# A change to a kernel

A Trainium2 kernel in raw Bass. Each change is traced through the code before it is run; then its result is given, and at the end why.

## The inputs

From the reference program:

~~~python
D_MODEL = 1024
BATCH = 1
SEQ = 2048
DEPTH = 1
CHUNK = 64
MEM_LEN = 256
D_CONV = 3 * D_MODEL // 8
CONV_K = 31
D_POOL = 3 * D_MODEL // 8
POOL_WINDOWS = (2, 4, 8, 16)
N_POOL_GROUPS = len(POOL_WINDOWS)
POOL_GROUP = D_POOL // N_POOL_GROUPS
D_MEM = D_MODEL - D_CONV - D_POOL
N_MEM_HEADS = 4
MEM_HEAD_DIM = D_MEM // N_MEM_HEADS
D_MIX = D_CONV + D_POOL + D_MEM
D_IN = 2 * D_CONV + D_POOL + D_MEM
D_FF = 11 * D_MODEL // 4
FFN_K = 3
LN_EPS = 1e-5
DEEPNORM_ALPHA = (2.0 * DEPTH) ** 0.25
DEEPNORM_BETA = (8.0 * DEPTH) ** -0.25
kernel_name = "hybrid_conv_pool_memxattn_deepnorm_encoder"
_drawn_inputs = setup_inputs
def setup_inputs(seed: int = 0) -> dict:
    key = jax.random.key(seed)
    ks = jax.random.split(key, 24)
    f32 = jnp.float32
    nrm = lambda k, shape, s: jax.random.normal(k, shape, f32) * s
    L = DEPTH
    return {
        "x": nrm(ks[0], (BATCH, SEQ, D_MODEL), 1.0),
        "mem": nrm(ks[1], (BATCH, MEM_LEN, D_MODEL), 1.0),
        "ln0_g": 1.0 + nrm(ks[2], (D_MODEL,), 0.02),
        "ln0_b": nrm(ks[3], (D_MODEL,), 0.02),
        "w_in": nrm(ks[4], (L, D_MODEL, D_IN), D_MODEL ** -0.5),
        "conv_w": nrm(ks[5], (L, CONV_K, D_CONV), CONV_K ** -0.5),
        "conv_b": nrm(ks[6], (L, D_CONV), 0.02),
        "conv_ln_g": 1.0 + nrm(ks[7], (L, D_CONV), 0.02),
        "conv_ln_b": nrm(ks[8], (L, D_CONV), 0.02),
        "pool_w": nrm(ks[9], (L, N_POOL_GROUPS, POOL_GROUP, POOL_GROUP), POOL_GROUP ** -0.5),
        "pool_scale": 1.0 + nrm(ks[10], (L, D_POOL), 0.1),
        "w_mk": nrm(ks[11], (L, D_MODEL, D_MEM), D_MODEL ** -0.5),
        "w_mv": nrm(ks[12], (L, D_MODEL, D_MEM), D_MODEL ** -0.5 * DEEPNORM_BETA),
        "w_out": nrm(ks[13], (L, D_MIX, D_MODEL), D_MIX ** -0.5 * DEEPNORM_BETA),
        "ln1_g": 1.0 + nrm(ks[14], (L, D_MODEL), 0.02),
        "ln1_b": nrm(ks[15], (L, D_MODEL), 0.02),
        "w_up": nrm(ks[16], (L, D_MODEL, 2 * D_FF), D_MODEL ** -0.5),
        "ffn_conv_w": nrm(ks[17], (L, FFN_K, 2 * D_FF), FFN_K ** -0.5),
        "ffn_conv_b": nrm(ks[18], (L, 2 * D_FF), 0.02),
        "w_down": nrm(ks[19], (L, D_FF, D_MODEL), D_FF ** -0.5 * DEEPNORM_BETA),
        "ln2_g": 1.0 + nrm(ks[20], (L, D_MODEL), 0.02),
        "ln2_b": nrm(ks[21], (L, D_MODEL), 0.02),
    }
def setup_inputs(seed=0):
    import zlib
    import numpy as np
    out = dict(_drawn_inputs(seed))
    spreads = {}
    factors = {'mem': 3.846,
     'ln0_g': 2.669,
     'ln0_b': 2.992,
     'conv_b': 7.414,
     'conv_ln_g': 40.429,
     'conv_ln_b': 44.094,
     'w_mk': 4.455,
     'w_mv': 3.731,
     'ln1_g': 2.757,
     'ln1_b': 2.748,
     'ffn_conv_b': 6.926,
     'ln2_g': 8.744,
     'ln2_b': 8.128}
    for name, (base, spread) in spreads.items():
        noise = np.random.default_rng([zlib.crc32(name.encode()), seed]).standard_normal(out[name].shape)
        drawn = base * np.exp(spread * noise) if base else spread * noise
        out[name] = __import__('jax').numpy.asarray(drawn.astype(out[name].dtype))
    for name, factor in factors.items():
        out[name] = (out[name] * factor).astype(out[name].dtype)
    return out
~~~

## The kernel

This version passes the check below. Parts that the changes do not touch are left out, as marked.

~~~python
import concourse.bass as bass
from concourse import mybir
from contextlib import ExitStack
F32 = mybir.dt.float32
F32R = mybir.dt.float32r
ACT = mybir.ActivationFunctionType
ALU = mybir.AluOpType
AX = mybir.AxisListType
P = 128
D = 1024
SEQ = 2048
KT = D // P
D_CONV = D_POOL = 3 * D // 8
CONV_K = 31
POOL_WINDOWS = (2, 4, 8, 16)
POOL_GROUP = D_POOL // len(POOL_WINDOWS)
HEADS = 4
D_MEM = D - D_CONV - D_POOL
HEAD_DIM = D_MEM // HEADS
MEM = 256
D_IN = 2 * D_CONV + D_POOL + D_MEM
D_FF = 11 * D // 4
FFB = D_FF // P
CT = D_CONV // P
QT = D_MEM // P
JT = D_IN // P
ALPHA = 2.0 ** 0.25
EPS = 1e-5
SCALE = HEAD_DIM ** -0.5
def exact_parts(hi_w, lo_w, hi_x, lo_x):
    return ((hi_w, hi_x), (hi_w, lo_x), (lo_w, hi_x))
def build_identity(nc, pool, ident, sem):
    pool.memset(ident[:, :], 0.0).then_inc(sem, 1)
    pool.wait_ge(sem, 1)
    pool.affine_select(out=ident[:, :], in_=ident[:, :], compare_op=ALU.not_equal, fill=1.0, base=0,
                       pattern=[[-1, P]], channel_multiplier=1).then_inc(sem, 1)
def rstd_on_pool(pool, st, half, step):
    n = step[1]
    pool.tensor_tensor(st[:, 13:14], st[:, 13:14], half[:, 1:2], ALU.add).then_inc(step[0], 1)
    pool.wait_ge(step[0], n + 1)
    pool.tensor_tensor(st[:, 14:15], st[:, 13:14], half[:, 0:1], ALU.pow).then_inc(step[0], 1)
    pool.wait_ge(step[0], n + 2)
    step[1] = n + 2
    return pool.tensor_scalar(st[:, 15:16], st[:, 12:13], st[:, 14:15], -1.0, ALU.mult, ALU.mult)
POOL_ROWS = []
for _g, _w in enumerate(POOL_WINDOWS):
    _c = _g * POOL_GROUP
    while _c < (_g + 1) * POOL_GROUP:
        _p = _c % P
        _n = min((_g + 1) * POOL_GROUP - _c, P - _p, {0: 128, 32: 32, 64: 64, 96: 32}[_p])
        POOL_ROWS.append((_c // P, _p, _n, _w))
        _c += _n
def input_phase(nc, a, x0_d, mix_d):
    CH = 512
    NCH = SEQ // CH
    TT = CH // P
    HALO = CONV_K - 1
    PH = max(POOL_WINDOWS)
    DT = CT - 1
    RING = 4
    GATE_AT, LOW_AT = 9, 12
    with ExitStack() as ctx:
        sb = lambda n, s, d=F32: ctx.enter_context(nc.sbuf_tensor(n, s, d))
        sem = lambda n: ctx.enter_context(nc.semaphore(n))
        w_hi = sb("win_hi", [P, KT, D_IN], F32R)
        w_lo = sb("win_lo", [P, KT, D_IN], F32R)
        xt_hi = sb("x0t_hi", [P, KT, CH], F32R)
        xt_lo = sb("x0t_lo", [P, KT, CH], F32R)
        xs = sb("x_in", [P, 2, D])
        x0 = sb("x0", [P, TT, D])
        glu = sb("glu", [P, DT, HALO + CH])
        glt_hi = sb("glu_last_hi", [P, HALO + CH], F32R)
        glt_lo = sb("glu_last_lo", [P, HALO + CH], F32R)
        diag = sb("tap_diag", [P, RING, 2, P], F32R)
        cwt_hi = sb("tap_hi", [P, CONV_K], F32R)
        cwt_lo = sb("tap_lo", [P, CONV_K])
        vg = sb("val_gate", [P, 2, CT, PH + CH])
        cp = sb("conv_pool", [P, 2, CT * CH])
        pin = sb("pool_in", [P, CT, PH + CH])
        qb = sb("q_out", [P, QT, CH])
        g_b = sb("ln0_gb", [P, 2, D])
        cw = sb("conv_w", [P, CT, CONV_K])
        cb = sb("conv_b", [P, CT])
        ident = sb("ident0", [P, P])
        half = sb("rstd_consts0", [P, 2])
        st = sb("ln0_stats", [P, TT, 16])
        rc = sb("pool_recip", [P, CT, PH])
        rw = sb("pool_recip_full", [P, CT, PH])
        ptmp = sb("pool_head", [P, CT, PH])
# ... lines 90 to 96 stand in the diff
        win_hi = sem("win_hi_done")
        win_lo = sem("win_lo_done")
        ln_stats = sem("ln0_stats_done")
        ln_var = sem("ln0_var")
        half_ok = sem("half0_ok")
        pchain = sem("pool_chain0")
        x0_norm = sem("x0_norm_done")
        x0_ready = sem("x0_ready")
        x0_stored = [sem(f"x0_stored{i}") for i in range(TT)]
        tp_ready = sem("x0t_psum")
        hi_done = sem("x0t_hi_done")
        lo_done = sem("x0t_lo_done")
        proj = sem("proj_done")
        evac = sem("proj_evac")
        conv_done = sem("conv_done")
        taps_hi = sem("taps_hi_done")
        taps_lo = sem("taps_lo_done")
        diag_ready = sem("diag_ready")
        last_gated = sem("glu_last_done")
        glt_hi_done = sem("glu_last_hi_done")
        glt_lo_done = sem("glu_last_lo_done")
        halo_hi = sem("halo_hi_done")
        tap_mm = sem("tap_mm_done")
        last_conv = sem("last_conv_done")
        pool_done = sem("pool_done")
        conv_stored = sem("conv_stored")
        pool_stored = sem("pool_stored")
        last_stored = sem("last_conv_stored")
        q_stored = sem("q_stored")
        chain = sem("dve_chain0")
        block = ctx.enter_context(nc.Block())
        order = [v for t in range(CT) for v in (t, CT + t)] + list(range(2 * CT, JT))
        def load_x(sp, c, u):
            if not (isinstance(c, int) and c * TT + u < 2):
                sp.wait_ge(x0_norm, c * TT + u - 1)
            sp.dma_start(xs[:, u % 2, :], a["x"][bass.ds(c * CH + u * P, P), :]).then_inc(x_loaded[u % 2], 16)
        def store_x0(sp, c, u):
            sp.wait_ge(x0_ready, c * TT + u + 1)
            sp.dma_start(x0_d[bass.ds(c * CH + u * P, P), :], x0[:, u, :]).then_inc(x0_stored[u], 16)
        def store_mix(sp, c):
            at = c * CH if isinstance(c, int) else sp.snap(c * CH)
            def rows(r, n):
                return mix_d[r:r + n * P, bass.ds(at, CH)].rearrange("(t p) s -> p t s", p=P)
            sp.wait_ge(conv_done, DT * (c + 1))
            sp.dma_start(rows(0, DT), cp[:, 0, 0:DT * CH].rearrange("p (t s) -> p t s", t=DT)).then_inc(conv_stored, 16)
            sp.wait_ge(evac, JT * (c + 1))
            sp.dma_start(rows(D_CONV + D_POOL, QT), qb[:, :, :]).then_inc(q_stored, 16)
            sp.wait_ge(pool_done, c + 1)
# ... lines 145 to 164 stand in the diff
            load_x(sp, 1, 1)
            def around(c, more):
                load_x(sp, c + 1, 2)
                load_x(sp, c + 1, 3)
                for u in range(TT):
                    store_x0(sp, c + 1, u)
                if more:
                    load_x(sp, c + 2, 0)
                    load_x(sp, c + 2, 1)
                store_mix(sp, c)
            with sp.Fori(0, NCH - 2) as c:
                around(c, True)
            around(NCH - 2, False)
            store_mix(sp, NCH - 1)
            for s in x0_stored + [conv_stored, pool_stored, q_stored, last_stored]:
                sp.wait_ge(s, 16 * NCH)
        @block.gpsimd
        def _(pool):
            build_identity(nc, pool, ident, ident_ok)
# ... lines 184 to 195 stand in the diff
                u, b = n // 2, n % 2
                if b == 0:
                    pe.wait_ge(x0_ready, c * TT + u + 1)
                if n >= 2:
                    pe.wait_ge(lo_done, c * 2 * TT + n - 1)
                for i in range(4):
                    k = 4 * b + i
                    last = pe.transpose(tp[:, b, i * P:(i + 1) * P], x0[:, u, k * P:(k + 1) * P], ident[:, :])
                last.then_inc(tp_ready, 1)
            def last_tile_conv(c, k):
                if k == 0:
                    pe.wait_ge(glt_lo_done, c + 1)
                    pe.wait_ge(evac, c * JT + 6)
                pe.wait_ge(diag_ready, c * CONV_K + k + 1)
                d_hi, d_lo = diag[:, k % RING, 0, :], diag[:, k % RING, 1, :]
                for i, (w, x) in enumerate(exact_parts(d_hi, d_lo, glt_hi[:, k:k + CH], glt_lo[:, k:k + CH])):
                    last = pe.matmul(wb[:, 5, :], w, x, start=(k == 0 and i == 0), stop=(k == CONV_K - 1 and i == 2))
                last.then_inc(tap_mm, 1)
            def project(c):
                pe.wait_ge(lo_done, 2 * TT * (c + 1))
                pe.wait_ge(win_lo, KT)
                for n, j in enumerate(order):
                    if n == 5:
                        pe.wait_ge(last_conv, c)
                    if n >= 6:
                        pe.wait_ge(evac, c * JT + n - 5)
                    cols = slice(j * P, (j + 1) * P)
                    for k in range(KT):
                        pairs = exact_parts(w_hi[:, k, cols], w_lo[:, k, cols], xt_hi[:, k, :], xt_lo[:, k, :])
                        for i, (w, x) in enumerate(pairs):
                            last = pe.matmul(wb[:, n % 6, :], w, x, start=(k == 0 and i == 0), stop=(k == KT - 1 and i == 2))
                    last.then_inc(proj, 1)
            pe.wait_ge(ident_ok, 2)
            for n in range(2 * TT):
                turn(0, n)
            with pe.Fori(0, NCH - 1) as c:
                project(c)
                for n in range(2 * TT):
                    turn(c + 1, n)
                    for k in range(4 * n, min(4 * n + 4, CONV_K)):
                        last_tile_conv(c, k)
            project(NCH - 1)
            for k in range(CONV_K):
                last_tile_conv(NCH - 1, k)
        @block.scalar
        def _(act):
            def norm(c, u):
                act.wait_ge(ln_stats, c * TT + u + 1)
                if not isinstance(c, int):
                    act.wait_ge(x0_stored[u], 16 * c)
                    act.wait_ge(tp_ready, 2 * TT * c)
                act.activation(x0[:, u, :], xs[:, u % 2, :], ACT.Identity, bias=st[:, u, 15:16], scale=st[:, u, 14:15]).then_inc(x0_norm, 1)
            def split_hi(c, n):
                u, b = n // 2, n % 2
                act.wait_ge(tp_ready, 2 * TT * c + n + 1)
                act.activation(xt_hi[:, 4 * b:4 * b + 4, u * P:(u + 1) * P], tp[:, b, :].rearrange("p (k t) -> p k t", k=4), ACT.Copy).then_inc(hi_done, 1)
            def evacuate(c):
                act.wait_ge(pool_done, c)
                for n, j in enumerate(order):
                    if n == 2 * CT:
                        last_tile_hi(c)
                    act.wait_ge(proj, c * JT + n + 1)
                    src = wb[:, n % 6, :]
                    if j < CT:
                        ins = act.activation(vg[:, 0, j, 0:CH], src, ACT.Copy)
                    elif j < 2 * CT:
                        ins = act.activation(vg[:, 1, j - CT, 0:CH], src, ACT.Sigmoid)
                    elif j < 3 * CT:
                        ins = act.activation(pin[:, j - 2 * CT, PH:PH + CH], src, ACT.Copy)
                    else:
                        act.wait_ge(q_stored, 16 * c)
                        ins = act.activation(qb[:, j - 3 * CT, :], src, ACT.Copy)
                    ins.then_inc(evac, 1)
            def tap_matrix(c, k):
                if k < RING:
                    act.wait_ge(tap_mm, c * CONV_K)
                else:
                    act.wait_ge(tap_mm, c * CONV_K + k - RING + 1)
                act.activation(diag[:, k % RING, 0, :], ident[:, :], ACT.Copy, scale=cwt_hi[:, k:k + 1].bitcast(F32))
                act.activation(diag[:, k % RING, 1, :], ident[:, :], ACT.Copy, scale=cwt_lo[:, k:k + 1]).then_inc(diag_ready, 1)
            def last_tile_hi(c):
                act.wait_ge(last_gated, c + 1)
                act.wait_ge(halo_hi, c + 1)
                act.activation(glt_hi[:, HALO:HALO + CH], vg[:, 0, DT, 0:CH], ACT.Copy).then_inc(glt_hi_done, 1)
            def last_tile_out(c):
                act.wait_ge(tap_mm, (c + 1) * CONV_K)
# ... lines 282 to 294 stand in the diff
            act.wait_ge(ident_ok, 2)
            with act.Fori(0, NCH - 1) as c:
                for u in range(TT):
                    norm(c + 1, u)
                evacuate(c)
                for k in range(RING):
                    tap_matrix(c, k)
                for n in range(2 * TT):
                    split_hi(c + 1, n)
                    for k in range(RING + 4 * n, min(RING + 4 * n + 4, CONV_K)):
                        tap_matrix(c, k)
                last_tile_out(c)
            evacuate(NCH - 1)
            for k in range(CONV_K):
                tap_matrix(NCH - 1, k)
            last_tile_out(NCH - 1)
        @block.vector
        def _(dve):
            made = [0]
            def link(ins):
                made[0] += 1
                ins.then_inc(chain, 1)
                dve.wait_ge(chain, made[0])
            def reset():
                dve.sem_clear(chain)
                made[0] = 0
            def stats(c, u):
                dve.wait_ge(x_loaded[u % 2], 16 * (c * (TT // 2) + u // 2 + 1))
                dve.bn_stats(st[:, u, 0:6], xs[:, u % 2, 0:512])
                link(dve.bn_stats(st[:, u, 6:12], xs[:, u % 2, 512:1024]))
                dve.bn_aggr(st[:, u, 12:14], st[:, u, 0:12]).then_inc(ln_var, 1)
            def affine(c, u):
                dve.wait_ge(x0_norm, c * TT + u + 1)
                link(dve.tensor_tensor(x0[:, u, :], x0[:, u, :], g_b[:, 0, :], ALU.mult))
                dve.tensor_tensor(x0[:, u, :], x0[:, u, :], g_b[:, 1, :], ALU.add).then_inc(x0_ready, 1)
            def layer_norm(c):
                stats(c, 0)
                for u in range(1, TT):
                    stats(c, u)
                    affine(c, u - 1)
                affine(c, TT - 1)
            def split_lo(c, n):
                u, b = n // 2, n % 2
                dve.wait_ge(hi_done, 2 * TT * c + n + 1)
                part = (slice(None), slice(4 * b, 4 * b + 4), slice(u * P, (u + 1) * P))
                dve.tensor_tensor(xt_lo[part], tp[:, b, :].rearrange("p (k t) -> p k t", k=4), xt_hi[part].bitcast(F32), ALU.subtract).then_inc(lo_done, 1)
            conv_of = lambda t: cp[:, 0, t * CH:(t + 1) * CH]
            def gate(c, t):
                dve.wait_ge(evac, c * JT + 2 * t + 2)
                link(dve.tensor_tensor(glu[:, t, HALO:HALO + CH], vg[:, 0, t, 0:CH], vg[:, 1, t, 0:CH], ALU.mult))
            def last_tile_gate(c):
                dve.wait_ge(evac, c * JT + 2 * CT)
                dve.tensor_tensor(vg[:, 0, DT, 0:CH], vg[:, 0, DT, 0:CH], vg[:, 1, DT, 0:CH], ALU.mult).then_inc(last_gated, 1)
            def last_tile_lo(c):
                dve.wait_ge(glt_hi_done, c + 1)
                dve.tensor_tensor(glt_lo[:, HALO:HALO + CH], vg[:, 0, DT, 0:CH], glt_hi[:, HALO:HALO + CH].bitcast(F32), ALU.subtract).then_inc(glt_lo_done, 1)
            def conv(c):
                done = [0] * DT
                for k in range(CONV_K):
                    if k == GATE_AT:
                        last_tile_gate(c)
                    if k == LOW_AT:
                        last_tile_lo(c)
                    for t in range(DT):
                        src = glu[:, t, k:k + CH]
                        if k == 0:
                            ins = dve.tensor_scalar(conv_of(t), src, cw[:, t, 0:1], cb[:, t:t + 1], ALU.mult, ALU.add)
                        else:
                            dve.wait_ge(chain, done[t])
                            ins = dve.scalar_tensor_tensor(out=conv_of(t), in0=src, scalar=cw[:, t, k:k + 1], in1=conv_of(t), op0=ALU.mult, op1=ALU.add)
                        if k < CONV_K - 1:
                            made[0] += 1
                            done[t] = made[0]
                            ins.then_inc(chain, 1)
                        else:
                            ins.then_inc(conv_done, 1)
            sums = (vg[:, 0, :, :], vg[:, 1, :, :])
            part = lambda x, t0, lo, hi: x[:, t0:CT, lo:hi]
            def pool_level(c, lvl):
# ... lines 374 to 379 stand in the diff
                src = pin[:, :, :] if lvl == 0 else sums[(lvl - 1) % 2]
                dst = sums[lvl % 2]
                link(dve.tensor_tensor(part(dst, t0, w - 1, L), part(src, t0, w - 1, L), part(src, t0, w - 1 - shift, L - shift), ALU.add))
                for t, p, n, ww in POOL_ROWS:
                    if ww != w:
                        continue
                    r = slice(p, p + n)
                    dve.tensor_tensor(ptmp[r, t, :], dst[r, t, PH:2 * PH], rc[r, t, :], ALU.mult)
                    last = dve.scalar_tensor_tensor(out=cp[r, 1, t * CH + PH:(t + 1) * CH], in0=dst[r, t, 2 * PH:], scalar=1.0 / w,
                                                    in1=pin[r, t, 2 * PH:], op0=ALU.mult, op1=ALU.subtract)
                return last
            def pool_end(last):
                link(last)
                link(dve.tensor_copy(rc[:, :, :], rw[:, :, :]))
                dve.tensor_tensor(cp[:, 1, :].rearrange("p (t s) -> p t s", t=CT)[:, :, 0:PH], ptmp[:, :, :], pin[:, :, PH:2 * PH], ALU.subtract).then_inc(pool_done, 1)
                link(dve.tensor_copy(pin[:, :, 0:PH], pin[:, :, CH:CH + PH]))
            def convs(c):
                dve.wait_ge(conv_stored, 16 * c)
                for t in range(DT):
                    gate(c, t)
                conv(c)
# ... lines 401 to 422 stand in the diff
            dve.wait_ge(win_lo, KT)
            reset()
            with dve.Fori(0, NCH - 1) as c:
                layer_norm(c + 1)
                convs(c)
                for lvl in range(len(POOL_WINDOWS)):
                    split_lo(c + 1, 2 * lvl)
                    split_lo(c + 1, 2 * lvl + 1)
                    last = pool_level(c, lvl)
                pool_end(last)
                dve.wait_ge(tap_mm, CONV_K * (c + 1))
                link(dve.tensor_copy(glt_lo[:, 0:HALO], glt_lo[:, CH:CH + HALO].bitcast(F32)))
                dve.wait_ge(chain, made[0])
                reset()
            convs(NCH - 1)
            for lvl in range(len(POOL_WINDOWS)):
                last = pool_level(NCH - 1, lvl)
            pool_end(last)
def mixing_phase(nc, a, x0_d, mix_d, x1_d):
    CH = 256
    NCH = SEQ // CH
    TT = CH // P
    MT = MEM // P
    with ExitStack() as ctx:
        sb = lambda n, s, d=F32: ctx.enter_context(nc.sbuf_tensor(n, s, d))
        sem = lambda n: ctx.enter_context(nc.semaphore(n))
        wo_hi = sb("wout_hi", [P, KT, D], F32R)
        wo_lo = sb("wout_lo", [P, KT, D], F32R)
        mx_hi = sb("mix_hi", [P, 2, KT, CH], F32R)
        mx_lo = sb("mix_lo", [P, 2, KT, CH], F32R)
        pt_hi = sb("probT_hi", [P, HEADS * MT, CH], F32R)
        pt_lo = sb("probT_lo", [P, HEADS * MT, CH], F32R)
        q_hi = sb("q_hi", [P, QT, CH], F32R)
        q_lo = sb("q_lo", [P, QT, CH], F32R)
        kt_hi = sb("keysT_hi", [P, QT, 2, MEM], F32R)
        kt_lo = sb("keysT_lo", [P, QT, 2, MEM], F32R)
        v_hi = sb("values_hi", [P, MT, HEADS, P], F32R)
        v_lo = sb("values_lo", [P, MT, HEADS, P], F32R)
        mc = sb("mix_in", [P, 2, KT, CH])
        prob = sb("probs", [P, TT, HEADS * MEM])
        xr = sb("x0_in", [P, 2, D])
        r1 = sb("x1_out", [P, 2, D])
        g_b = sb("ln1_gb", [P, 2, D])
        csq = sb("conv_sq", [P, CT, CH])
        csum = sb("conv_sum", [P, 2, CH])
        crs = sb("conv_rstd", [P, CH])
        eps = sb("eps", [P, 1])
        cln = sb("conv_ln", [P, 2, CT])
        psc = sb("pool_scale", [P, CT])
        ones = sb("channel_mean", [P, P])
        ident = sb("ident1", [P, P])
        half = sb("rstd_consts1", [P, 2])
        st = sb("ln1_stats", [P, 2, 16])
        sm = sb("softmax_stats", [P, TT, 4 * HEADS])
        ps_s = ctx.enter_context(nc.psum_tensor("scores_ps", [P, 2, 512], F32))
        ps_t = ctx.enter_context(nc.psum_tensor("probT_ps", [P, 2, 512], F32))
        ps_o = ctx.enter_context(nc.psum_tensor("attn_ps", [P, 512], F32))
        ps_m = ctx.enter_context(nc.psum_tensor("moment_ps", [P, 512], F32))
        ps_y = ctx.enter_context(nc.psum_tensor("y_ps", [P, 2, 512], F32))
        consts = sem("consts1")
        ident_ok = sem("ident1_ok")
        land = [sem(f"prep_loaded{i}") for i in range(6)]
        prep_hi = sem("prep_hi")
        prep_lo = sem("prep_lo")
        prep_zero = sem("prep_zero")
        prep_mm = sem("prep_mm")
        prep_ev = sem("prep_evac")
        kv_lo = sem("kv_lo_done")
        wo_land = [sem(f"wout_loaded{i}") for i in range(2)]
        wo_h = sem("wout_hi_done")
        wo_l = sem("wout_lo_done")
        fold_mm = sem("pool_fold_mm")
        fold_hi = sem("pool_fold_hi")
# ... lines 496 to 564 left out
        def _(sp):
# ... lines 566 to 577 left out
            for k in range(KT):
# ... lines 579 to 599 left out
            with sp.Fori(1, NCH // 2 - 1) as h:
# ... lines 601 to 610 left out
        def _(pool):
# ... lines 612 to 616 left out
            with pool.Fori(0, NCH) as c:
# ... lines 618 to 623 left out
        def _(pe):
# ... lines 625 to 661 left out
            def project(c, s, n):
# ... lines 663 to 670 left out
                for k in range(KT):
                    for i, (w, x) in enumerate(exact_parts(mx_hi[:, s, k, tok], mx_lo[:, s, k, tok], wo_hi[:, k, cols], wo_lo[:, k, cols])):
                        last = pe.matmul(ps_y[:, b, :], w, x, start=(k == 0 and i == 0), stop=(k == KT - 1 and i == 2))
# ... lines 674 to 676 left out
            for t in range(QT):
                for k in range(KT):
                    cols = slice(t * P, (t + 1) * P)
                    for i, (w, x) in enumerate(exact_parts(wk_hi[:, k, cols], wk_lo[:, k, cols], memT_hi[:, k, :], memT_lo[:, k, :])):
                        last = pe.matmul(ps_s[:, t, 0:MEM], w, x, start=(k == 0 and i == 0), stop=(k == KT - 1 and i == 2))
                last.then_inc(prep_mm, 1)
            for t in range(MT):
                for k in range(KT):
                    cols = slice(t * P, (t + 1) * P)
                    for i, (w, x) in enumerate(exact_parts(memT_hi[:, k, cols], memT_lo[:, k, cols], wv_hi[:, k, :], wv_lo[:, k, :])):
                        last = pe.matmul(ps_t[:, t, 0:D_MEM], w, x, start=(k == 0 and i == 0), stop=(k == KT - 1 and i == 2))
                last.then_inc(prep_mm, 1)
            pe.wait_ge(prep_lo, 4)
            pe.wait_ge(wo_l, KT)
# ... lines 691 to 722 left out
            with pe.Fori(1, NCH // 2) as h:
# ... lines 724 to 728 left out
        def _(act):
            def query_hi(c, s):
                act.wait_ge(mc_loaded[s], 16 * (c // 2 + 1) if isinstance(c, int) else 8 * (c - s) + 16)
                act.wait_ge(s_ready, c * TT)
                act.activation(q_hi[:, :, :], mc[:, s, 2 * CT:KT, :], ACT.Copy).then_inc(q_h, 1)
            def pooled_hi(c, s):
                if not (isinstance(c, int) and c < 2):
                    act.wait_ge(y_ready, (c - 1) * 2 * TT)
                act.activation(mx_hi[:, s, CT:2 * CT, :], mc[:, s, CT:2 * CT, :], ACT.Copy).then_inc(p_h, 1)
# ... lines 738 to 751 left out
            def swish(c, s):
# ... lines 753 to 757 left out
                act.activation(mx_hi[:, s, 0:CT, :], csq[:, :, :], ACT.Copy).then_inc(c_hi, 1)
            def turned_hi(c, u):
                for b in range(2):
# ... lines 761 to 763 left out
                    act.activation(pt_hi[:, 4 * b:4 * b + 4, u * P:(u + 1) * P], ps_t[:, b, :].rearrange("p (k t) -> p k t", k=4), ACT.Copy).then_inc(t_hi, 1)
            def attn_hi(c, s):
                act.wait_ge(o_ready, c + 1)
                act.activation(mx_hi[:, s, 2 * CT:KT, :], ps_o[:, :].rearrange("p (t s) -> p t s", t=QT), ACT.Copy).then_inc(o_hi, 1)
# ... lines 768 to 771 left out
            act.activation(memT_hi, r_memT, ACT.Copy).then_inc(prep_hi, 1)
            act.wait_ge(land[1], 16)
            act.activation(wk_hi, r_wk, ACT.Copy).then_inc(prep_hi, 1)
            act.wait_ge(land[2], 16)
            act.activation(wv_hi, r_wv, ACT.Copy).then_inc(prep_hi, 1)
            for k in range(KT):
                act.wait_ge(wo_land[k % 2], 16 * (k // 2 + 1))
                act.activation(wo_hi[:, k, :], r1[:, k % 2, :], ACT.Copy).then_inc(wo_h, 1)
            act.wait_ge(prep_zero, 6)
            for t in range(QT):
                act.wait_ge(prep_mm, t + 1)
                for h in range(2):
                    r = slice(h * HEAD_DIM, (h + 1) * HEAD_DIM)
                    last = act.activation(kt_hi[r, t, h, :], ps_s[r, t, 0:MEM], ACT.Copy)
                last.then_inc(prep_ev, 1)
            for t in range(MT):
                act.wait_ge(prep_mm, QT + t + 1)
                for h in range(HEADS):
                    o = (h % 2) * HEAD_DIM
                    last = act.activation(v_hi[:, t, h, o:o + HEAD_DIM], ps_t[:, t, h * HEAD_DIM:(h + 1) * HEAD_DIM], ACT.Copy)
                last.then_inc(prep_ev, 1)
            act.wait_ge(prep_zero, 7)
            act.activation(pw_hi, r_pw, ACT.Copy).then_inc(prep_hi, 1)
            for n in range(2 * CT):
# ... lines 796 to 798 left out
                act.activation(wo_hi[:, CT + ci, b * 512:(b + 1) * 512], src, ACT.Copy).then_inc(fold_hi, 1)
# ... lines 800 to 819 left out
            with act.Fori(1, NCH // 2 - 1) as h:
# ... lines 821 to 828 left out
        def _(dve):
            made = [0]
            def link(ins):
                made[0] += 1
                ins.then_inc(chain, 1)
                dve.wait_ge(chain, made[0])
# ... lines 835 to 837 left out
            def query_lo(c, s):
                dve.wait_ge(q_h, c + 1)
                dve.tensor_tensor(q_lo[:, :, :], mc[:, s, 2 * CT:KT, :], q_hi[:, :, :].bitcast(F32), ALU.subtract).then_inc(q_l, 1)
                link(dve.tensor_tensor(csum[:, 0, :], mc[:, s, 0, :], mc[:, s, 1, :], ALU.add))
                dve.tensor_tensor(csum[:, 0, :], csum[:, 0, :], mc[:, s, 2, :], ALU.add).then_inc(c_sum, 1)
            def pooled_lo(c, s):
                dve.wait_ge(p_h, c + 1)
                dve.tensor_tensor(mx_lo[:, s, CT:2 * CT, :], mc[:, s, CT:2 * CT, :], mx_hi[:, s, CT:2 * CT, :].bitcast(F32), ALU.subtract).then_inc(p_l, 1)
            def maxima(c, u):
                dve.wait_ge(s_ready, c * TT + u + 1)
                link(dve.tensor_reduce(sm[:, u, 0:HEADS], ps_s[:, :, :].rearrange("p t (h m) -> p (t h) m", m=MEM), AX.X, ALU.max))
                dve.tensor_scalar(sm[:, u, HEADS:2 * HEADS], sm[:, u, 0:HEADS], -SCALE, None, ALU.mult).then_inc(s_max, 1)
            def normalise(c, u):
                dve.wait_ge(s_exp, c * TT + u + 1)
                link(dve.reciprocal(sm[:, u, 3 * HEADS:4 * HEADS], sm[:, u, 2 * HEADS:3 * HEADS]))
# ... lines 853 to 856 left out
            def deviations(c, s):
                dve.wait_ge(c_mean, c + 1)
                mean = ps_m[:, 0:CH].rearrange("p (o s) -> p o s", o=1).to_broadcast((P, CT, CH))
                dve.tensor_tensor(mc[:, s, 0:CT, :], mc[:, s, 0:CT, :], mean, ALU.subtract).then_inc(c_dev, 1)
            def square_sum(c):
                dve.wait_ge(c_sq, c + 1)
                link(dve.tensor_tensor(csum[:, 1, :], csq[:, 0, :], csq[:, 1, :], ALU.add))
                dve.tensor_tensor(csum[:, 1, :], csum[:, 1, :], csq[:, 2, :], ALU.add).then_inc(c_sum2, 1)
            def scale_conv(c, s):
                dve.wait_ge(c_std, c + 1)
                link(dve.reciprocal(crs[:, :], crs[:, :]))
                rstd = crs[:, :].rearrange("p (o s) -> p o s", o=1).to_broadcast((P, CT, CH))
                dve.tensor_tensor(mc[:, s, 0:CT, :], mc[:, s, 0:CT, :], rstd, ALU.mult).then_inc(c_scl, 1)
            def conv_lo(c, s):
                dve.wait_ge(c_hi, c + 1)
                dve.tensor_tensor(mx_lo[:, s, 0:CT, :], csq[:, :, :], mx_hi[:, s, 0:CT, :].bitcast(F32), ALU.subtract).then_inc(c_lo, 1)
            def turned_lo(c, u):
                for b in range(2):
                    dve.wait_ge(t_hi, 2 * (c * TT + u) + b + 1)
                    part = (slice(None), slice(4 * b, 4 * b + 4), slice(u * P, (u + 1) * P))
                    dve.tensor_tensor(pt_lo[part], ps_t[:, b, :].rearrange("p (k t) -> p k t", k=4), pt_hi[part].bitcast(F32), ALU.subtract).then_inc(t_lo, 1)
            def attn_lo(c, s):
                dve.wait_ge(o_hi, c + 1)
                dve.tensor_tensor(mx_lo[:, s, 2 * CT:KT, :], ps_o[:, :].rearrange("p (t s) -> p t s", t=QT), mx_hi[:, s, 2 * CT:KT, :].bitcast(F32), ALU.subtract).then_inc(o_lo, 1)
# ... lines 881 to 888 left out
            def statistics(c, u):
                dve.wait_ge(y_used, 2 * (c * TT + u) + 2)
                dve.bn_stats(st[:, u, 0:6], r1[:, u, 0:512])
                link(dve.bn_stats(st[:, u, 6:12], r1[:, u, 512:1024]))
                dve.bn_aggr(st[:, u, 12:14], st[:, u, 0:12]).then_inc(ln_var, 1)
            def affine(c, u):
                dve.wait_ge(ln_norm, c * TT + u + 1)
                link(dve.tensor_tensor(r1[:, u, :], r1[:, u, :], g_b[:, 0, :], ALU.mult))
# ... lines 897 to 901 left out
            for n, (lo, raw, hi) in enumerate(((memT_lo, r_memT, memT_hi), (wk_lo, r_wk, wk_hi), (wv_lo, r_wv, wv_hi))):
                dve.wait_ge(prep_hi, n + 1)
                dve.tensor_tensor(lo, raw, hi.bitcast(F32), ALU.subtract).then_inc(prep_lo, 1)
            for k in range(KT):
                dve.wait_ge(wo_h, k + 1)
                dve.tensor_tensor(wo_lo[:, k, :], r1[:, k % 2, :], wo_hi[:, k, :].bitcast(F32), ALU.subtract).then_inc(wo_l, 1)
            dve.wait_ge(prep_zero, 6)
            for t in range(QT):
                dve.wait_ge(prep_ev, t + 1)
                for h in range(2):
                    r = slice(h * HEAD_DIM, (h + 1) * HEAD_DIM)
                    dve.tensor_tensor(kt_lo[r, t, h, :], ps_s[r, t, 0:MEM], kt_hi[r, t, h, :].bitcast(F32), ALU.subtract).then_inc(kv_lo, 1)
            for t in range(MT):
                dve.wait_ge(prep_ev, QT + t + 1)
                for h in range(2):
# ... lines 917 to 920 left out
                    dve.tensor_tensor(dst, src, hi.bitcast(F32), ALU.subtract).then_inc(kv_lo, 1)
# ... lines 922 to 927 left out
            dve.tensor_tensor(pw_lo, r_pw, pw_hi.bitcast(F32), ALU.subtract).then_inc(prep_lo, 1)
            for n in range(2 * CT):
# ... lines 930 to 933 left out
                dve.tensor_tensor(wo_lo[part], src, wo_hi[part].bitcast(F32), ALU.subtract).then_inc(fold_lo, 1)
# ... lines 935 to 967 left out
            with dve.Fori(1, NCH // 2 - 1) as h:
# ... lines 969 to 983 left out
def ffn_phase(nc, a, x1_d, out):
# ... lines 985 to 987 left out
    with ExitStack() as ctx:
        sb = lambda n, s, d=F32: ctx.enter_context(nc.sbuf_tensor(n, s, d))
        sem = lambda n: ctx.enter_context(nc.semaphore(n))
        xt_hi = sb("x1t_hi", [P, KT, HT], F32R)
        xt_lo = sb("x1t_lo", [P, KT, HT], F32R)
        res = sb("residual", [P, 2, NT, D])
        raw = sb("ffn_w_raw", [P, 3, D])
        wg_hi = sb("wgate_hi", [P, KT, P], F32R)
        wg_lo = sb("wgate_lo", [P, KT, P], F32R)
        wv_hi = sb("wvalue_hi", [P, KT, P], F32R)
        wv_lo = sb("wvalue_lo", [P, KT, P], F32R)
# ... lines 999 to 1022 left out
        raw_loaded = [sem(f"ffn_w_loaded{i}") for i in range(3)]
# ... lines 1024 to 1049 left out
        def _(sp):
            def load_w(s, i, which):
                sp.wait_ge(wlo[which], s)
                if which == DOWN:
                    src = a["w_down"][bass.ds(i * P, P), :]
                else:
                    src = a["w_up"][bass.ds((which * FFB + i) * P, P), :]
                sp.dma_start(raw[:, which, :], src).then_inc(raw_loaded[which], 16)
            def load_x(hf, t):
                at = hf * HT + t * P
                sp.dma_start(res[:, hf, t, :], x1_d[at:at + P, :]).then_inc(x_second if hf else x_loaded[t], 16)
# ... lines 1061 to 1064 left out
            for t in range(NT):
                load_x(0, t)
                if t == 1:
                    load_w(0, 0, GATE)
                if t == 3:
                    load_w(0, 0, VALUE)
            sp.dma_start(fw[:, :, :, :], a["ffn_conv_w"]).then_inc(consts, 16)
            sp.dma_start(fb[:, :, :], a["ffn_conv_b"]).then_inc(consts, 16)
            load_w(0, 0, DOWN)
            for n, v in enumerate((a["ln2_g"], a["ln2_b"])):
                sp.dma_start(g_b[:, n, :], v.rearrange("(o n) -> o n", o=1).to_broadcast((P, D))).then_inc(gb_loaded, 16)
            for t in range(NT):
                load_x(1, t)
            def load_block(s, i):
                for which in (GATE, VALUE, DOWN):
                    load_w(s, i, which)
            with sp.Fori(1, FFB) as i:
# ... lines 1082 to 1084 left out
            with sp.Fori(2, NT + 2) as i:
                load_block(i + FFB, i)
                store(0, i - 2)
            with sp.Fori(NT + 2, FFB) as i:
# ... lines 1089 to 1093 left out
        def _(pool):
# ... lines 1095 to 1098 left out
            for first, slots in ((0, (0, 0)), (NT, (0, 1))):
                with pool.Fori(0, NT // 2) as c:
# ... lines 1101 to 1106 left out
        def _(pe):
# ... lines 1108 to 1123 left out
            def up(s, n):
                which, b = n // 2, n % 2
                w_hi, w_lo = ((wg_hi, wg_lo), (wv_hi, wv_lo))[which]
# ... lines 1127 to 1130 left out
                for k in range(KT):
                    for i, (w, x) in enumerate(exact_parts(w_hi[:, k, :], w_lo[:, k, :], xt_hi[:, k, tok], xt_lo[:, k, tok])):
                        last = pe.matmul(ps_u[:, which, tok], w, x, start=(k == 0 and i == 0), stop=(k == KT - 1 and i == 2))
# ... lines 1134 to 1160 left out
            with pe.Fori(1, FFB) as s:
                block(s)
            turn(1)
            with pe.Fori(FFB, 2 * FFB) as s:
# ... lines 1165 to 1168 left out
        def _(act):
            def weights_hi(s, which):
                act.wait_ge(raw_loaded[which], 16 * (s + 1))
                if which == GATE:
                    act.wait_ge(up_done, 4 * s - 2)
                    dst = wg_hi[:, :, :].rearrange("p k c -> p (k c)")
                elif which == VALUE:
                    act.wait_ge(up_done, 4 * s)
                    dst = wv_hi[:, :, :].rearrange("p k c -> p (k c)")
                else:
                    act.wait_ge(down_done, NT * s)
                    dst = wd_hi[:, :]
                act.activation(dst, raw[:, which, :], ACT.Copy).then_inc(whi[which], 1)
            def evacuate(s, i, which):
# ... lines 1183 to 1185 left out
                act.activation(ub[:, which, 2:2 + HT], ps_u[:, which, :], ACT.Copy).then_inc(evac[which], 1)
                past = carry[:, which, bass.ds(i, 1), :].rearrange("p a b -> p (a b)")
                act.activation(ub[:, which, 0:2], past, ACT.Copy).then_inc(own, 1)
                act.wait_ge(own, 1)
                act.activation(ub_tail[:, :], ub[:, which, HT:HT + 2], ACT.Copy).then_inc(own, 1)
                act.wait_ge(own, 2)
                act.activation(past, ub_tail[:, :], ACT.Copy)
# ... lines 1193 to 1197 left out
            def hidden_hi(s):
                act.wait_ge(h_mul, s + 1)
                act.wait_ge(down_done, NT * s)
                act.activation(h_hi[:, :], cv[:, GATE, :], ACT.Copy).then_inc(hhi, 1)
# ... lines 1202 to 1204 left out
            def turned_hi(hf, t):
                for b in range(2):
                    act.wait_ge(tp_ready, 2 * (hf * NT + t) + b + 1)
                    act.activation(xt_hi[:, 4 * b:4 * b + 4, t * P:(t + 1) * P],
                                   ps_u[:, t % 2, b * 512:(b + 1) * 512].rearrange("p (k t) -> p k t", k=4), ACT.Copy).then_inc(xhi, 1)
            def block(s, i, more=True, finish=None, turning=False):
# ... lines 1211 to 1213 left out
                if more:
                    weights_hi(s + 1, GATE)
# ... lines 1216 to 1223 left out
                if more:
                    weights_hi(s + 1, VALUE)
                weights_hi(s, DOWN)
                hidden_hi(s)
            for t in range(NT):
                turned_hi(0, t)
                if t == 3:
                    act.wait_ge(raw_loaded[GATE], 16)
                    act.activation(wg_hi[:, :, :].rearrange("p k c -> p (k c)"), raw[:, GATE, :], ACT.Copy).then_inc(whi[GATE], 1)
            weights_hi(0, VALUE)
# ... lines 1234 to 1236 left out
            with act.Fori(1, FFB - 1) as i:
# ... lines 1238 to 1240 left out
            with act.Fori(1, NT + 1) as i:
                block(i + FFB, i, finish=i - 1)
            with act.Fori(NT + 1, FFB - 1) as i:
# ... lines 1244 to 1248 left out
        def _(dve):
            made = [0]
            def link(ins):
                made[0] += 1
                ins.then_inc(chain, 1)
                dve.wait_ge(chain, made[0])
# ... lines 1255 to 1258 left out
            def weights_lo(s, which):
# ... lines 1260 to 1265 left out
                dve.tensor_tensor(lo, raw[:, which, :], hi.bitcast(F32), ALU.subtract).then_inc(wlo[which], 1)
            def conv(s, i, which):
                dve.wait_ge(tap0[which], s + 1)
                link(dve.scalar_tensor_tensor(out=cv[:, which, :], in0=ub[:, which, 1:1 + HT], scalar=fw[:, which, bass.ds(i, 1), 1],
# ... lines 1270 to 1276 left out
            def hidden_lo(s):
                dve.wait_ge(hhi, s + 1)
                dve.tensor_tensor(h_lo[:, :], cv[:, GATE, :], h_hi[:, :].bitcast(F32), ALU.subtract).then_inc(hlo, 1)
# ... lines 1280 to 1288 left out
            def statistics(tile, slot):
                dve.bn_stats(st[:, slot, 0:6], tile[:, 0:512])
                link(dve.bn_stats(st[:, slot, 6:12], tile[:, 512:1024]))
                dve.bn_aggr(st[:, slot, 12:14], st[:, slot, 0:12]).then_inc(ln_var, 1)
            def affine(tile, n):
                dve.wait_ge(ln_norm, n + 1)
                link(dve.tensor_tensor(tile, tile, g_b[:, 0, :], ALU.mult))
# ... lines 1296 to 1316 left out
            def turned_lo(hf, t):
                for b in range(2):
                    dve.wait_ge(xhi, 2 * (hf * NT + t) + b + 1)
                    part = (slice(None), slice(4 * b, 4 * b + 4), slice(t * P, (t + 1) * P))
                    dve.tensor_tensor(xt_lo[part], ps_u[:, t % 2, b * 512:(b + 1) * 512].rearrange("p (k t) -> p k t", k=4),
                                      xt_hi[part].bitcast(F32), ALU.subtract).then_inc(xlo, 1)
# ... lines 1323 to 1331 left out
            with dve.Fori(2, FFB) as i:
# ... lines 1333 to 1341 left out
            with dve.Fori(2, NT + 1) as i:
                block(1, i + FFB, i, finish=i - 1)
                reset()
            with dve.Fori(NT + 1, FFB - 1) as i:
# ... lines 1346 to 1367 left out
def kernel(**inputs):
# ... lines 1369 to 1374 left out
    laid = {
# ... lines 1376 to 1378 left out
        "w_in": i["w_in"][0],
# ... lines 1380 to 1387 left out
        "w_up": i["w_up"][0].reshape(KT, P, 2 * FFB, P).transpose(2, 1, 0, 3).reshape(2 * FFB * P, D),
# ... lines 1389 to 1403 left out
~~~

## The check

Each version is built for the chip and then run in the instruction-level simulator with its race detector on. The run must end, and the outputs must be finite and agree with the reference within bounds. A version can fail by a data race, a semaphore race, a deadlock, NaN or inf, wrong values, a read of memory that it has not written, or a refusal by the build. The simulator fills memory that was never written with NaN and refuses most reads of bytes that still belong to an earlier tile.

## Change 1, to the kernel above

~~~diff
--- before.py
+++ after.py
@@ -90,7 +90,8 @@
         tp = ctx.enter_context(nc.psum_tensor("tp0", [P, 2, 512], F32))
         wb = ctx.enter_context(nc.psum_tensor("wb0", [P, 6, 512], F32))
         x_loaded = [sem(f"x_loaded{i}") for i in range(2)]
-        raw_loaded = [sem(f"win_loaded{i}") for i in range(2)]
+        raw_loaded = [sem(f"win_loaded{i}") for i in range(KT)]
+        recip_ok = sem("pool_recip_ok")
         consts = sem("consts0")
         gb_loaded = sem("gb0_loaded")
         ident_ok = sem("ident0_ok")
@@ -145,20 +146,27 @@
             sp.dma_start(rows(D_CONV, CT), cp[:, 1, :].rearrange("p (t s) -> p t s", t=CT)).then_inc(pool_stored, 16)
             sp.wait_ge(last_conv, c + 1)
             sp.dma_start(mix_d[DT * P:D_CONV, bass.ds(at, CH)], cp[:, 0, DT * CH:]).then_inc(last_stored, 16)
+        flat = cp[:, :, :].rearrange("p a s -> p (a s)"), vg[:, :, :, :].rearrange("p a t s -> p (a t s)"), pin[:, :, :].rearrange("p t s -> p (t s)")
+        landing = [flat[0][:, 0:D_IN], flat[0][:, D_IN:2 * D_IN], flat[1][:, 0:D_IN], flat[1][:, D_IN:2 * D_IN], flat[2][:, 0:D_IN]]
         @block.sync
         def _(sp):
+            def load_w(k):
+                if k >= len(landing):
+                    sp.wait_ge(win_lo, k - len(landing) + 1)
+                sp.dma_start(landing[k % len(landing)], a["w_in"][k * P:(k + 1) * P, :]).then_inc(raw_loaded[k], 16)
             load_x(sp, 0, 0)
             load_x(sp, 0, 1)
+            load_w(0)
             sp.dma_start(g_b[:, 0, :], a["ln0_g"].rearrange("(o n) -> o n", o=1).to_broadcast((P, D))).then_inc(gb_loaded, 16)
             sp.dma_start(g_b[:, 1, :], a["ln0_b"].rearrange("(o n) -> o n", o=1).to_broadcast((P, D))).then_inc(gb_loaded, 16)
-            load_x(sp, 0, 2)
-            load_x(sp, 0, 3)
+            for k in range(1, KT):
+                load_w(k)
+                if k == 1:
+                    load_x(sp, 0, 2)
+                if k == 2:
+                    load_x(sp, 0, 3)
             sp.dma_start(cw[:, :, :], a["conv_w"]).then_inc(consts, 16)
             sp.dma_start(cb[:, :], a["conv_b"]).then_inc(consts, 16)
-            for k in range(KT):
-                if k >= 2:
-                    sp.wait_ge(win_lo, k - 1)
-                sp.dma_start(cp[:, k % 2, 0:D_IN], a["w_in"][k * P:(k + 1) * P, :]).then_inc(raw_loaded[k % 2], 16)
             for u in range(TT):
                 store_x0(sp, 0, u)
             load_x(sp, 1, 0)
@@ -184,12 +192,21 @@
             pool.memset(half[:, 0:1], -0.5).then_inc(half_ok, 1)
             pool.memset(half[:, 1:2], EPS).then_inc(half_ok, 1)
             pool.wait_ge(half_ok, 2)
-            with pool.Fori(0, NCH) as c:
+            def rstds(c):
                 step = [pchain, 0]
                 for u in range(TT):
                     pool.wait_ge(ln_var, c * TT + u + 1)
                     rstd_on_pool(pool, st[:, u, :], half, step).then_inc(ln_stats, 1)
                 pool.sem_clear(pchain)
+            rstds(0)
+            for t, p, n, w in POOL_ROWS:
+                pool.memset(rw[p:p + n, t, :], 1.0 / w)
+                pool.memset(rc[p:p + n, t, w - 1:PH], 1.0 / w)
+                for i in range(w - 1):
+                    pool.memset(rc[p:p + n, t, i:i + 1], 1.0 / (i + 1))
+            pool.memset(ptmp[:, :, :], 0.0).then_inc(recip_ok, 1)
+            with pool.Fori(1, NCH) as c:
+                rstds(c)
         @block.tensor
         def _(pe):
             def turn(c, n):
@@ -282,13 +299,14 @@
                 act.wait_ge(last_stored, 16 * c)
                 act.activation(cp[:, 0, DT * CH:], wb[:, 5, :], ACT.Identity, bias=cb[:, DT:DT + 1]).then_inc(last_conv, 1)
                 act.activation(glt_hi[:, 0:HALO], glt_hi[:, CH:CH + HALO].bitcast(F32), ACT.Copy).then_inc(halo_hi, 1)
+            def weights_hi(k):
+                act.wait_ge(raw_loaded[k], 16)
+                act.activation(w_hi[:, k, :], landing[k % len(landing)], ACT.Copy).then_inc(win_hi, 1)
             for u in range(TT):
                 norm(0, u)
             for n in range(2 * TT):
                 split_hi(0, n)
-            for k in range(KT):
-                act.wait_ge(raw_loaded[k % 2], 16 * (k // 2 + 1))
-                act.activation(w_hi[:, k, :], cp[:, k % 2, 0:D_IN], ACT.Copy).then_inc(win_hi, 1)
+                weights_hi(n)
             act.wait_ge(consts, 32)
             act.activation(cwt_hi[:, :], cw[:, DT, :], ACT.Copy).then_inc(taps_hi, 1)
             act.wait_ge(taps_lo, 1)
@@ -374,6 +392,7 @@
                 w = POOL_WINDOWS[lvl]
                 L, shift = PH + CH, w // 2
                 if lvl == 0:
+                    dve.wait_ge(recip_ok, 1)
                     dve.wait_ge(evac, c * JT + 3 * CT)
                     dve.wait_ge(pool_stored, 16 * c)
                 t0 = min(t for t, _, _, ww in POOL_ROWS if ww >= w)
@@ -401,22 +420,17 @@
                 dve.wait_ge(conv_done, DT * (c + 1))
                 link(dve.tensor_copy(glu[:, :, 0:HALO], glu[:, :, CH:CH + HALO]))
             dve.memset(glu[:, :, 0:HALO], 0.0)
-            link(dve.memset(vg[:, 0, 0, 0:HALO], 0.0))
-            dve.tensor_copy(glt_lo[:, 0:HALO], vg[:, 0, 0, 0:HALO])
-            dve.tensor_copy(glt_hi[:, 0:HALO], vg[:, 0, 0, 0:HALO]).then_inc(halo_hi, 1)
-            dve.memset(pin[:, :, 0:PH], 0.0)
-            for t, p, n, w in POOL_ROWS:
-                dve.memset(rw[p:p + n, t, :], 1.0 / w)
-                link(dve.memset(rc[p:p + n, t, :], 1.0 / w))
-                for i in range(w - 1):
-                    dve.memset(rc[p:p + n, t, i:i + 1], 1.0 / (i + 1))
+            link(dve.memset(qb[:, 0, 0:HALO], 0.0))
+            dve.tensor_copy(glt_lo[:, 0:HALO], qb[:, 0, 0:HALO])
+            dve.tensor_copy(glt_hi[:, 0:HALO], qb[:, 0, 0:HALO]).then_inc(halo_hi, 1)
             dve.wait_ge(gb_loaded, 32)
             layer_norm(0)
             for n in range(2 * TT):
                 split_lo(0, n)
-            for k in range(KT):
-                dve.wait_ge(win_hi, k + 1)
-                dve.tensor_tensor(w_lo[:, k, :], cp[:, k % 2, 0:D_IN], w_hi[:, k, :].bitcast(F32), ALU.subtract).then_inc(win_lo, 1)
+                dve.wait_ge(win_hi, n + 1)
+                dve.tensor_tensor(w_lo[:, n, :], landing[n % len(landing)], w_hi[:, n, :].bitcast(F32), ALU.subtract).then_inc(win_lo, 1)
+            dve.wait_ge(win_lo, KT)
+            dve.memset(pin[:, :, 0:PH], 0.0)
             dve.wait_ge(taps_hi, 1)
             dve.tensor_tensor(cwt_lo[:, :], cw[:, DT, :], cwt_hi[:, :].bitcast(F32), ALU.subtract).then_inc(taps_lo, 1)
             dve.wait_ge(consts, 32)
~~~

### Trace

1. Hunks in order.
- H1: `raw_loaded` grows from 2 to KT = 8 semaphores; new `recip_ok`.
- H2: `landing` = five views of D_IN = 1408 columns in `cp`, `cp`, `vg`, `vg`, `pin`; `load_w(k)` waits `win_lo`; the x loads are interleaved; `cw`/`cb` loads come after the weights.
- H3: Pool runs `rstds(0)`, fills `rw`, `rc`, `ptmp`, increments `recip_ok`, then loops from 1.
- H4: ACT `weights_hi(n)` follows each `split_hi(0, n)`.
- H5: DVE waits `recip_ok` at pool level 0.
- H6: the halo zero source moves to `qb`; the DVE `rc`/`rw` fills go; `w_lo` is interleaved with `split_lo`; the `pin` halo memset moves behind `win_lo >= KT`.

2. Bounds of `landing`. `cp` has 2·1536 = 3072 columns, `vg` 2·3·528 = 3168, both at least 2816. `pin` has 3·528 = 1584, at least 1408. All are contiguous within a partition. 2·TT = 8 = KT, so n indexes all of `w_hi`. No SBUF tensor is added.

3. Slot reuse. k = 0..4 go to slots 0..4. k = 5, 6, 7 go to slots 0, 1, 2 after `win_lo` ≥ 1, 2, 3. `win_lo` = m follows the DVE read for k = m−1, which waited `win_hi` ≥ m, so the ACT read is also complete. Each `raw_loaded[k]` has one DMA and one wait at 16, so no other increment can meet it.

4. Deadlock? SP order: x0, x1, w0, g, b, w1, x2 (`x0_norm` ≥ 1), w2, x3 (`x0_norm` ≥ 2), w3, w4, w5..w7, consts.
- norm(0,0) and norm(0,1) need only x0, x1, `gb_loaded` on DVE and Pool's `rstds(0)`.
- `win_lo` ≥ 1 needs ACT to pass all four norms, split_hi(0,0) and weights_hi(0); x3 and w0 are issued earlier.
- weights_hi(5) needs `win_lo` ≥ 1, which DVE gives at n = 0.
- PE turn(0,n) needs `lo_done` ≥ n−1, that is split_lo(n−2), which stands behind w_lo(n−3), needing weights_hi(n−3), issued earlier on ACT.
- The wait on `consts` ≥ 32 comes after the loop.
No cycle forms. `rstds(0)` and `Fori(1, NCH)` still give 16 `ln_stats` increments.

5. Later writers of the landing bytes. ACT writes `vg` after `proj` ≥ 1, and `project` holds `pe.wait_ge(win_lo, KT)`. DVE writes `cp` after its own `dve.wait_ge(win_lo, KT)`. ACT's `cp[:, 0, DT * CH:]` write follows `tap_mm`. These are all ordered behind the eighth `w_lo`.

6. The `pin` halo. The w4 DMA covers flat columns 0..1407. The halos sit at 0..15, 528..543 and 1056..1071, all inside that range. `dve.wait_ge(win_lo, KT)` precedes `dve.memset(pin[:, :, 0:PH], 0.0)`, so the zeros land after the last read of slot 4. The first reader is pool_level(0,0), after many `link` waits on later DVE instructions. The Trainium skill's VectorE page warns that a same-engine read-after-write is unsafe without a semaphore. Those later completed links supply one here.

7. `qb` as zero source. `link(dve.memset(qb[:, 0, 0:HALO], 0.0))` orders the two copies behind it. The next writer is ACT's evacuation at j = 9, after `proj`, hence after `win_lo` = 8, incremented by later DVE instructions. `vg[:, 0, 0, 0:HALO]` is no longer zeroed, but evacuate(0) writes `vg[:, 0, 0, 0:CH]` before gate(0,0). The pooling sums read only ranges written by the previous level (level 1 reads from column 1, level 0 wrote from column 1).

8. Pool's fills: legality and overlap. All operands are fp32 in SBUF. POOL_ROWS: (0,0,96,2), (0,96,32,4), (1,0,64,4), (1,64,64,8), (2,0,32,8), (2,32,32,16), (2,64,64,16). Starts are 0/32/64/96. `rc` columns w−1..15 and 0..w−2 are disjoint and cover all 16. For w = 16 the first slice is `15:16`. That disjointness replaces the removed `link`, which was the only wait in the removed block. The values match the old ones.

9. Does `recip_ok` cover the earlier memsets? Only `pool.memset(ptmp[:, :, :], 0.0).then_inc(recip_ok, 1)` increments. The Trainium skill's GPSIMD page says each Q7 core starts the next instruction once its share of the previous one is finished, and completion needs all eight cores. The `ptmp` memset spans all 128 partitions, so its completion follows every core's share of the `rc` and `rw` fills. `dve.wait_ge(recip_ok, 1)` precedes DVE's reads of `rc` and `rw`, its `ptmp` writes, and the `rc` copy in `pool_end`. The semaphore is incremented once and never cleared, so trips 1, 2 and the tail pass it at once.

10. `pchain` across the peeled trip. `rstd_on_pool` ends with `pool.wait_ge(step[0], n + 2)`, so `pchain` = 8 is observed before `pool.sem_clear(pchain)`. Before, the next increment came in the next loop trip. Now memsets stand between, none touching `pchain`. The next increment follows `ln_var` ≥ 5, which needs layer_norm(1) on DVE, far later. The clear now runs once in straight-line code and the increments resume inside the loop. How the detector treats that boundary is not visible in the printed lines.

11. `consts` and `cw`. DVE reads `cw[:, DT, :]` after `taps_hi` ≥ 1, which ACT gives after `act.wait_ge(consts, 32)`. Two DMAs feed `consts`, and only the full 32 is waited on. Moving them later changes no count.

12. `x_loaded` and `xs`. load_x(0,2) overwrites `xs[:, 0]` after `x0_norm` ≥ 1, and norm(0,0) itself followed stats(0,0) through `ln_var` and `ln_stats`. The counts stay 16, 16, 32, 32. The second increment of `x_loaded[0]` cannot arrive before the wait for 16 has passed.

13. `tp` banks in the prologue. split_hi reads after `tp_ready`, split_lo after `hi_done`, and PE rewrites bank b after `lo_done`. The inserted weight instructions touch no PSUM, so ACT and DVE never meet on one bank: split_hi(n+2) needs turn(n+2), which needs split_lo(n).

14. `win_hi`/`win_lo` waits. DVE now waits `win_lo` ≥ 8 twice, and SP waits at 1, 2 and 3. Only DVE increments it, in order, by 1 each time. `chain` receives fewer prologue links, and `made` tracks the count before `reset()`.

15. Weighing. No certain fault follows from the printed lines. The riskiest new access is DVE's read of `rc`/`rw`, written by Pool memsets that carry no increment of their own. It is closed by `.then_inc(recip_ok, 1)` on the full-partition `ptmp` memset and `dve.wait_ge(recip_ok, 1)`. Next come the `pin` landing against its halo, closed by `dve.wait_ge(win_lo, KT)`, and the peeled `pchain` clear. The residual risk is a data or semaphore race report at one of those places. The version is expected to pass.

Verdict before the run: it passes the check (chance of passing: 80 in 100).

### Result

The version failed with a data race.

~~~text
RaceCondition: Serialization hazard (Pool instruction with Q7 core 6 writing SBUF partitions 96-111 then Pool instruction with Q7 core 0 writing SBUF partitions 96-111): the earlier instruction is Pool instruction #21 and engine Pool is only synchronized with Pool instructions through #20 when the current instruction issues; two Q7 cores both reading, or both writing, the same 16 SBUF partitions at the same time can corrupt data and hang the Pool engine (seen on trn2 hardware). Make the Pool engine wait for the earlier instruction's completion before it issues the current one.
Earlier instruction:
I-259 :  PL TensorScalarPtr wait:S[pool_chain0]>=8 out=[dt.float32@ln0_stats_set+63:[[64, 128], [1, 1]]] in=[dt.float32@ln0_stats_set+60:[[64, 128], [1, 1]], dt.float32@ln0_stats_set+62:[[64, 128], [1, 1]], -1] op0=AluOpType.mult reverse0=False op1=AluOpType.mult reverse1=False apply_transpose=False is_tensor_scalar_addr=False is_scalar_tensor_tensor=False is_tensor_tensor_scan=False negate_second_output=False  update:S[ln0_stats_done]++1
Current instruction:
I-264 :  PL Memset out=[dt.float32@pool_recip_full_set+4608:[[48, 32], [1, 16]]] mode=Const constant=1048576000 
~~~

## Trying a fix

The message pairs Pool #21, the closing `tensor_scalar` of `rstds(0)` on all 128 partitions, with the `rw` memset of row (0,96,32,4): start 96, 16 columns, constant 0.25. Cores are counted from the operand's start, so partitions 96-111 belong to core 6 in #21 and core 0 in the memset. Pool waited only `pchain` >= 8, which is #20. The added fill loop on Pool set this off. The same slip recurs wherever the start moves: 0, 96, 0, 64, 0, 32, 64, and back to 0 for `ptmp`. A repair needs completion of #21 before the rows, and of each row before the next start. Within a row the cores match, so one increment on its last memset suffices. `recip_ok` then reaches 8, and DVE must wait for that full count.

~~~diff
--- before.py
+++ after.py
@@ -200,9 +200,12 @@
                 pool.sem_clear(pchain)
             rstds(0)
-            for t, p, n, w in POOL_ROWS:
+            pool.wait_ge(ln_stats, TT)
+            for row, (t, p, n, w) in enumerate(POOL_ROWS):
                 pool.memset(rw[p:p + n, t, :], 1.0 / w)
                 pool.memset(rc[p:p + n, t, w - 1:PH], 1.0 / w)
                 for i in range(w - 1):
-                    pool.memset(rc[p:p + n, t, i:i + 1], 1.0 / (i + 1))
+                    last = pool.memset(rc[p:p + n, t, i:i + 1], 1.0 / (i + 1))
+                last.then_inc(recip_ok, 1)
+                pool.wait_ge(recip_ok, row + 1)
             pool.memset(ptmp[:, :, :], 0.0).then_inc(recip_ok, 1)
             with pool.Fori(1, NCH) as c:
@@ -393,5 +396,5 @@
                 L, shift = PH + CH, w // 2
                 if lvl == 0:
-                    dve.wait_ge(recip_ok, 1)
+                    dve.wait_ge(recip_ok, len(POOL_ROWS) + 1)
                     dve.wait_ge(evac, c * JT + 3 * CT)
                     dve.wait_ge(pool_stored, 16 * c)
~~~

`ln_stats` >= 4 completes #21, and each row's wait drains its cores before the start partition moves, including before `ptmp`. Seven rows plus `ptmp` give 8, the count DVE now needs. Only Pool increments either semaphore, and later increments follow these waits, so no count race or cycle appears. Remaining risks are a detector that wants every memset waited on singly, and a race elsewhere in the interleaved weight loads or the peeled `pchain` clear, hidden until now. Chance of passing: 87 in 100.

The patched version passed the check.

The pass confirms waits on `ln_stats` and between rows as a cure; a chip was not tried. "The same slip recurs wherever the start moves" is too wide: moving to (1,0,64,4), (2,0,32,8) or (2,64,64,16) meets no partitions held by a different core, once the waits that the other moves need are in place. Some waits thus give up overlap of rows; with the `ln_stats` wait just before row (0,96,32,4), the first row could run beside #21, whose cores it shares. Neither wait nor the raised `recip_ok` count ran alone.

## Why change 1 failed

The rule comes from the message: two Q7 cores must not both read, or both write, the same 16 partitions unordered. Here the two writes go to different tensors. `ln_stats` is incremented by each closing `tensor_scalar`, but Pool did not wait on it. Before the change that was safe, because every Pool operand in `input_phase` started at partition 0. The message reports corruption and hangs on trn2, and this kernel on a chip is not run.

The trace in hindsight. Step 8 went wrong. It listed "Starts are 0/32/64/96" and went on with "That disjointness replaces the removed `link`". It took disjoint bytes to be enough for Pool instructions to follow each other without a wait. No step set the new memsets against the final `tensor_scalar` of `rstds(0)`.

Step 10 visited that boundary only for `pchain`. Its statement that `rstd_on_pool` ends with `pool.wait_ge(step[0], n + 2)` is false: the function ends with `return pool.tensor_scalar(st[:, 15:16], ...)`, issued after that wait. Step 9 used the GPSIMD warning only for DVE's readers. It did not ask whether the fills may run beside each other.

The sign was in the printed code: `rw[p:p + n, t, :]` with p = 96 after a 128-partition write, and no Pool wait between them.

Step 15's ranking was wrong. The patched version keeps both the `recip_ok` handover, now with a count of 8, and the peeled `pchain` clear, and it passed.

To carry over. When partition-sliced instructions are moved onto GpSimd, compare each instruction's start partition with those of the earlier Pool instructions not yet waited for. Where two reads or two writes give the same partitions to different cores because their starts differ, look for a Pool wait on the earlier one's completion, even if the tensors differ.
